# Row-sum kernel re-tiled from sixteen-row to fifteen-row blocks, with a separate eight-row remainder block for the tail

A Trainium2 kernel in Tile, reviewed for correctness before it was run.

## The reference

~~~python
import numpy as np
def setup_inputs():
    batch, seq, dim = 32, 512, 1024
    return {
        "x": np.random.randn(batch, seq, dim).astype(np.float32),
    }
def reference(x: np.ndarray) -> np.ndarray:
    return np.sum(x, axis=-1).astype(np.float32)
import numpy as _np_drawn
_drawn = setup_inputs
def setup_inputs():
    _np_drawn.random.seed(184264718)
    return _drawn()
~~~

## The kernel before

This version passed the check below.

~~~python
import copy
from contextlib import ExitStack
import concourse.bass as bass
import concourse.tile as tile
from concourse import bass_utils, mybir
from concourse._compat import with_exitstack
def issue_first_load_at_entry(nc):
    main, *rest = nc.main_func.blocks
    SP = mybir.EngineType.SP
    for block in rest:
        insts = list(block.instructions)
        at = next(
            (k for k, i in enumerate(insts) if isinstance(i, mybir.InstDMACopy) and i.engine == SP),
            None,
        )
        if at is None:
            continue
        load = insts.pop(at)
        assert not load.sync_info.on_wait
        block.instructions = insts
        entry = list(main.instructions)
        k = next(k for k, i in enumerate(entry) if isinstance(i, mybir.InstDrain) and i.engine == SP)
        main.instructions = entry[:k] + [load] + entry[k:]
        return
def order_waits(nc):
    def with_first(inst, names):
        waits = sorted(
            inst.sync_info.on_wait, key=lambda w: not (w.ant_name or "").startswith(names)
        )
        info = mybir.SyncInfo(on_wait=waits, on_update=inst.sync_info.on_update)
        return copy.replace(inst, sync_info=info)
    SP = mybir.EngineType.SP
    for block in nc.main_func.blocks:
        insts = list(block.instructions)
        for k, inst in enumerate(insts):
            if inst.sync_info is None or len(inst.sync_info.on_wait) < 2:
                continue
            if isinstance(inst, (mybir.InstActivation, mybir.InstCustomDveAnt)):
                insts[k] = with_first(inst, "DMA")
            elif isinstance(inst, mybir.InstDMACopy) and inst.engine == SP:
                insts[k] = with_first(inst, "DVE")
        block.instructions = insts
def wait_for_the_store_at_the_clear(nc):
    end = nc.main_func.blocks[-1]
    insts = list(end.instructions)
    stored = [
        i.sync_info.on_update[0].ant_name
        for b in nc.main_func.blocks
        for i in b.instructions
        if isinstance(i, mybir.InstDMACopy) and i.engine == mybir.EngineType.SP
    ][-1]
    at = next(
        k
        for k, i in enumerate(insts)
        if isinstance(i, mybir.InstDrain) and i.engine == mybir.EngineType.SP
    )
    info = insts[at].sync_info
    (wait,) = [w for w in info.on_wait if w.ant_name == stored]
    rest = [w for w in info.on_wait if w.ant_name != stored]
    insts[at] = copy.replace(
        insts[at], sync_info=mybir.SyncInfo(on_wait=rest, on_update=info.on_update)
    )
    clear = next(
        k
        for k, i in enumerate(insts)
        if i.engine == mybir.EngineType.Pool and isinstance(i, mybir.InstISA)
    )
    info = insts[clear].sync_info
    assert info is None or not (info.on_wait or info.on_update)
    insts[clear] = copy.replace(
        insts[clear], sync_info=mybir.SyncInfo(on_wait=[wait], on_update=[])
    )
    at = next(
        k
        for k in range(clear + 1, len(insts))
        if insts[k].engine == mybir.EngineType.Pool and isinstance(insts[k], mybir.InstEventSemaphore)
    )
    assert insts[at].sync_info.on_wait and "gather" in insts[at].sync_info.on_wait[0].ant_name
    met = insts.pop(at)
    insts.insert(clear, met)
    end.instructions = insts
@with_exitstack
def kernel_body(
    ctx: ExitStack,
    tc: tile.TileContext,
    x: bass.AP,
    out: bass.AP,
):
    nc = tc.nc
    nc.at_finalize(issue_first_load_at_entry)
    nc.at_finalize(order_waits)
    nc.at_finalize(wait_for_the_store_at_the_clear)
    fp32 = mybir.dt.float32
    P = 128
    batch, seq, dim = x.shape
    rows = batch * seq
    J = rows // P
    BIG = 16
    x_g = x.flatten_outer_dims().rearrange("(g p j) d -> g p j d", p=P, j=BIG)
    out_v = out.rearrange("b s -> (b s)").rearrange("(g p j) -> p g j", p=P, j=BIG)
    def rows_from(j, n):
        return x_g[j // BIG, :, j % BIG : j % BIG + n, :]
    last = J // BIG - 1
    FIRST = 7
    pieces = (536, 488)
    with (
        tc.tile_pool(name="in", bufs=3) as inpool,
        tc.tile_pool(name="unread", bufs=4, space=bass.MemoryType.PSUM) as upool,
        tc.tile_pool(name="stage", bufs=1) as stpool,
        tc.manual_schedule(),
    ):
        sums = stpool.tile([P, J], fp32)
        def vec(dst, src):
            return nc.vector.tensor_reduce(
                out=dst, in_=src, axis=mybir.AxisListType.X, op=mybir.AluOpType.add
            )
        def hold(inst, until, reason):
            tc.add_manual_dep(
                inst.ins,
                until.ins.name,
                mybir.DependencyInfo(mybir.DependencyClass.Sync, mybir.DependencyReason.DATA),
                reason=reason,
            )
        def halves(dst, src):
            n = src.shape[-1] // 2
            return nc.vector.tensor_tensor_reduce(
                out=src[:, :n],
                in0=src[:, :n],
                in1=src[:, n:],
                scale=1.0,
                scalar=0.0,
                op0=mybir.AluOpType.add,
                op1=mybir.AluOpType.add,
                accum_out=dst,
            )
        def act(dst, src, n):
            unread = upool.tile([P, dim], fp32)
            nc.scalar.activation(
                out=unread[:, :n],
                in_=src,
                func=mybir.ActivationFunctionType.Copy,
                accum_out=dst,
            )
        sums_of = []
        def rows(t, a, n, j, n_act, pairs=False):
            nv = n - n_act
            block = t[:, a * dim : (a + n) * dim].rearrange("p (n d) -> p n d", d=dim)
            load = nc.sync.dma_start(out=block, in_=rows_from(j, n))
            if pairs:
                for q in range(nv):
                    sums_of.append(halves(sums[:, j + q : j + q + 1], block[:, q, :]))
            else:
                sums_of.append(vec(sums[:, j : j + nv], block[:, :nv, :]))
            for q in range(nv, n):
                act(sums[:, j + q : j + q + 1], block[:, q, :], dim)
            return load
        def store(eng, g0, g1):
            return eng.dma_start(
                out=out_v[:, g0:g1],
                in_=sums[:, g0 * BIG : g1 * BIG].rearrange("p (g j) -> p g j", j=BIG),
            )
        j = last * BIG
        t = inpool.tile([P, BIG * dim + 4], fp32)
        rows(t, 0, FIRST, j, 0)
        first = sums_of[-1]
        for g in range(last):
            t = inpool.tile([P, BIG * dim + 4], fp32)
            if g < last - 1:
                load = rows(t, 0, BIG, g * BIG, 0)
            else:
                rows(t, 0, BIG, g * BIG, 7, pairs=True)
            if g == 1:
                hold(load, first, "no descriptors of later loads while the first ones start")
        t = inpool.tile([P, BIG * dim + 4], fp32)
        rows(t, FIRST, 6, j + FIRST, 2, pairs=True)
        two = rows(t, FIRST + 6, 2, j + FIRST + 6, 1, pairs=True)
        a = BIG - 1
        j += a
        c, width = pieces
        whole = t[:, a * dim + c : BIG * dim + 2]
        nc.vector.memset(whole[:, width + 1 :], 0.0)
        part = t[:, a * dim : a * dim + c]
        nc.sync.dma_start(out=part, in_=rows_from(j, 1)[:, 0, :c])
        nc.sync.dma_start(out=whole[:, 1 : width + 1], in_=rows_from(j, 1)[:, 0, c:])
        hold(store(nc.scalar, 0, last), two, "its packets come behind those of the loads")
        halves(whole[:, :1], part)
        halves(sums[:, j : j + 1], whole)
        store(nc.sync, last, last + 1)
_INS = ['x']
_OUTS = [((32, 512), 'float32')]
def kernel(**inputs):
    import numpy as _np
    import concourse.bacc as _bacc
    import concourse.tile as _tile
    from concourse import mybir as _mybir
    from concourse.bass_utils import run_bass_kernel_spmd as _run
    nc = _bacc.Bacc("TRN2", target_bir_lowering=False, num_devices=1)
    arrays, args = {}, []
    for name in _INS:
        a = _np.ascontiguousarray(inputs[name])
        if a.dtype.kind in "iu":
            a = a.astype(_np.int64)
        arrays[f"in_{name}_dram"] = a
        args.append(nc.dram_tensor(f"in_{name}_dram", a.shape, _mybir.dt.from_np(a.dtype), kind="ExternalInput").ap())
    for i, (shape, dtype) in enumerate(_OUTS):
        dt = _mybir.dt.from_np(_np.dtype(dtype))
        args.append(nc.dram_tensor(f"out_{i}_dram", shape, dt, kind="ExternalOutput").ap())
    with _tile.TileContext(nc) as tc:
        kernel_body(tc, *args)
    r = _run(nc, [arrays], core_ids=[0])
    got = tuple(r.results[0][f"out_{i}_dram"] for i in range(len(_OUTS)))
    return got[0]
~~~

## The change

The change splits the 128 rows held by each partition into eight blocks of fifteen rows and a remainder of eight. All large loads then have one size, the short opening load and its hold disappear, and the input tile shrinks to exactly 15 × 1024 floats. The remainder gets its own views of x and out, and is loaded as five rows, two rows and one row cut into two pieces, so that little work is left after the last byte arrives. The first 120 columns of sums are stored early from the scalar queue, and the last eight are stored at the end from sync.

~~~diff
--- before.py
+++ after.py
@@ -94,15 +94,19 @@
     P = 128
     batch, seq, dim = x.shape
     rows = batch * seq
     J = rows // P
-    BIG = 16
-    x_g = x.flatten_outer_dims().rearrange("(g p j) d -> g p j d", p=P, j=BIG)
-    out_v = out.rearrange("b s -> (b s)").rearrange("(g p j) -> p g j", p=P, j=BIG)
-    def rows_from(j, n):
-        return x_g[j // BIG, :, j % BIG : j % BIG + n, :]
-    last = J // BIG - 1
-    FIRST = 7
+    BIG = 15
+    blocks = J // BIG
+    REST = J - blocks * BIG
+    assert REST == 8
+    x_r = x.flatten_outer_dims()
+    cut = blocks * P * BIG
+    x_g = x_r[:cut, :].rearrange("(g p j) d -> g p j d", p=P, j=BIG)
+    x_e = x_r[cut:, :].rearrange("(p j) d -> p j d", p=P, j=REST)
+    out_r = out.rearrange("b s -> (b s)")
+    out_g = out_r[:cut].rearrange("(g p j) -> p g j", p=P, j=BIG)
+    out_e = out_r[cut:].rearrange("(p j) -> p j", p=P, j=REST)
     pieces = (536, 488)
     with (
         tc.tile_pool(name="in", bufs=3) as inpool,
         tc.tile_pool(name="unread", bufs=4, space=bass.MemoryType.PSUM) as upool,
@@ -140,53 +144,45 @@
                 in_=src,
                 func=mybir.ActivationFunctionType.Copy,
                 accum_out=dst,
             )
-        sums_of = []
-        def rows(t, a, n, j, n_act, pairs=False):
+        def rows(t, a, src, j, n_act, pairs=False):
+            n = src.shape[1]
             nv = n - n_act
             block = t[:, a * dim : (a + n) * dim].rearrange("p (n d) -> p n d", d=dim)
-            load = nc.sync.dma_start(out=block, in_=rows_from(j, n))
+            load = nc.sync.dma_start(out=block, in_=src)
             if pairs:
                 for q in range(nv):
-                    sums_of.append(halves(sums[:, j + q : j + q + 1], block[:, q, :]))
+                    halves(sums[:, j + q : j + q + 1], block[:, q, :])
             else:
-                sums_of.append(vec(sums[:, j : j + nv], block[:, :nv, :]))
+                vec(sums[:, j : j + nv], block[:, :nv, :])
             for q in range(nv, n):
                 act(sums[:, j + q : j + q + 1], block[:, q, :], dim)
             return load
-        def store(eng, g0, g1):
-            return eng.dma_start(
-                out=out_v[:, g0:g1],
-                in_=sums[:, g0 * BIG : g1 * BIG].rearrange("p (g j) -> p g j", j=BIG),
-            )
-        j = last * BIG
-        t = inpool.tile([P, BIG * dim + 4], fp32)
-        rows(t, 0, FIRST, j, 0)
-        first = sums_of[-1]
-        for g in range(last):
-            t = inpool.tile([P, BIG * dim + 4], fp32)
-            if g < last - 1:
-                load = rows(t, 0, BIG, g * BIG, 0)
+        for g in range(blocks):
+            t = inpool.tile([P, BIG * dim], fp32)
+            if g < blocks - 1:
+                rows(t, 0, x_g[g], g * BIG, 0)
             else:
-                rows(t, 0, BIG, g * BIG, 7, pairs=True)
-            if g == 1:
-                hold(load, first, "no descriptors of later loads while the first ones start")
-        t = inpool.tile([P, BIG * dim + 4], fp32)
-        rows(t, FIRST, 6, j + FIRST, 2, pairs=True)
-        two = rows(t, FIRST + 6, 2, j + FIRST + 6, 1, pairs=True)
-        a = BIG - 1
-        j += a
+                rows(t, 0, x_g[g], g * BIG, 6, pairs=True)
+        j = cut // P
+        t = inpool.tile([P, BIG * dim], fp32)
+        rows(t, 0, x_e[:, :5, :], j, 1, pairs=True)
+        two = rows(t, 5, x_e[:, 5:7, :], j + 5, 1, pairs=True)
         c, width = pieces
-        whole = t[:, a * dim + c : BIG * dim + 2]
+        a = 7
+        whole = t[:, a * dim + c : (a + 1) * dim + 2]
         nc.vector.memset(whole[:, width + 1 :], 0.0)
         part = t[:, a * dim : a * dim + c]
-        nc.sync.dma_start(out=part, in_=rows_from(j, 1)[:, 0, :c])
-        nc.sync.dma_start(out=whole[:, 1 : width + 1], in_=rows_from(j, 1)[:, 0, c:])
-        hold(store(nc.scalar, 0, last), two, "its packets come behind those of the loads")
+        nc.sync.dma_start(out=part, in_=x_e[:, a, :c])
+        nc.sync.dma_start(out=whole[:, 1 : width + 1], in_=x_e[:, a, c:])
+        early = nc.scalar.dma_start(
+            out=out_g, in_=sums[:, :j].rearrange("p (g j) -> p g j", j=BIG)
+        )
+        hold(early, two, "its packets come behind those of the loads")
         halves(whole[:, :1], part)
-        halves(sums[:, j : j + 1], whole)
-        store(nc.sync, last, last + 1)
+        halves(sums[:, j + a : j + a + 1], whole)
+        nc.sync.dma_start(out=out_e, in_=sums[:, j:])
 _INS = ['x']
 _OUTS = [((32, 512), 'float32')]
 def kernel(**inputs):
     import numpy as _np
~~~

## The check

The check is the build for the chip, then a run in the instruction-level simulator with its race detector on. The run must end, and the outputs must be finite and agree with the reference within bounds. The ways it can end:

A. it passes
B. a data race: two accesses to the same memory (SBUF, PSUM or DRAM) that nothing orders, a PSUM bank conflict among them
C. a semaphore race: a wait that different increments can meet, or an increment or clear that is not ordered with a wait and can change what the wait sees
D. deadlock or hang: instructions wait on each other for ever, whether the build finds the cycle, the simulator stops, or the run times out
E. NaN or inf turns up in an output or on the way
F. wrong values: finite, but they differ from the reference by more than the check allows
G. a read of memory that was never written or still holds another tile's data, or an access out of bounds
H. the build refuses the kernel: no space, an operand or instruction that the hardware rules do not allow, or a check of the builder such as low-precision accumulation
I. the chip stops the program with an error

## The review, before the run

**Indices.** rows = 16384, J = 128, blocks = 8, REST = 8, cut = 15360.
- `x_g` is [8,128,15,1024] and `x_e` is [128,8,1024].
- Row g·1920+p·15+j goes to sums[p, 15g+j] and leaves through `out_g`[p,g,j]. Its largest index is 127·15+7·1920+14 = 15359.
- `out_e` starts at 15360, so the two stores are disjoint in DRAM.
- Tail columns: halves 120–123, act 124, halves 125, act 126, and `sums[:, j + a : j + a + 1]` = 127. Each of the 128 columns is written exactly once.

**Tail geometry.** With a = 7:
- `part` is t[7168:7704] and `whole` is t[7704:8194], 490 wide.
- Element 0 is written by the accumulator of `halves(whole[:, :1], part)`. Elements 1–488 come from the load and element 489 from the memset.
- The halves are 268+268 and 245+245. No byte is read unwritten, and 8194 is below 15360, so dropping the "+4" is safe.

**Space.** Three tiles of 60 KiB plus 512 bytes of sums is less than before, and under the roughly 208 KiB the Trainium skill's SBUF page gives as usable. The PSUM pool is unchanged: four tiles of two banks, written only by ACT.

**Slots.** g0..g7 take slots 0,1,2,0,1,2,0,1, and the remainder takes slot 2 after g5.
- g5 is read only by one DVE reduce, since n_act is 0 for g < 7. The remainder's first load waits for that reduce, and the other three loads follow on the same SP queue.
- The memset now lands on column 8193, which g5's load did write; before, it was a column no load touched. It runs on DVE after the tail halves. Those wait on a load that itself waited for g5's reduce, so both the WAR and the WAW are ordered.

**Semaphores.** There are 14 DMAs in the same engine order as before: 12 loads on SP, one ACT store, one SP store. If the eight hardware lanes rotate in order, DMA 8–13 reuse the lanes of DMA 0–5.
- DMA 8–11 are issued after the reduce of g5, which follows the reduces of g0–g3, so every wait at 16 has been met.
- The early store waits for `two` and for g7's sums, past every use of lane 4 at 16. The last store comes after DMA 8's wait on g5.
- DVE still has 7 reduces, 9+4+1 halves, the memset and two final halves. ACT falls from 10 activations to 8.

**Removed hold.** It only delayed the third load. Loads 0–2 now fly together into three different slots on three lanes. DMA 3 waits for slot 0's reduce, and `order_waits` only permutes waits.

**Finalize hooks.**
- The first SP DMA is g0's load into a fresh slot, so `assert not load.sync_info.on_wait` holds.
- The last SP DMA is still the final store on a lane different from the early store's. The single match in `wait_for_the_store_at_the_clear` remains, and the early store's wait stays in the SP drain.

**Early store.** It reads sums[:, :120], while later writers touch 120–127 only. Its ACT and DVE producers are tracked dependencies. The [128,8,15] shapes match, and 60-byte runs are slow but legal.

**Same-engine read after write.** `whole[:, 0]` is written by one halves and read by the next. The Trainium skill's VectorE page says this needs a semaphore. Tile tracks the pair, and the code is unchanged here.

**Descriptors.** A 60 KiB run per partition over 128 partitions is far below the per-engine limit in the skill's DMA page.

**Numerics.** These are fp32 sums of 1024 normal values, with the same operations as before.

**Deadlock.** SP waits on DVE work that depends only on earlier loads. ACT's store follows all its activations. No cycle exists.

**Least trust:** the three finalize hooks, which depend on the exact shape of the emitted program. DMA count and order are unchanged, so they should match as before.

Chances: A 0.91, B 0.02, C 0.02, D 0.01, E 0.005, F 0.01, G 0.01, H 0.01, I 0.005.

Forecast: A

## The result

The version passed the check. It also gave the right result on a Trainium2 chip.

## Why

The version passed the check and gave the right result on the chip. No run with a part left out is shown, so the reasons below come from the code and the counts.

**Coverage of the sums.** With J = 128 and `BIG = 15`, there are 8 blocks and `REST` is 8, so `cut` is 15360. Block g, partition p, row j is row 1920g + 15p + j, and its sum sits in column 15g + j. The store through `out_g` uses the same formula, and `out_e` carries the remainder row 15360 + 8p + j. Columns 0–119 come from the blocks and 120–127 from the remainder calls and the final `halves(sums[:, j + a : j + a + 1], whole)`, each once. The fifteen-row pattern could not have carried the remainder, because it takes rows in multiples of 128 · 15 = 1920 and 1024 are left.

**The tail inside the smaller tile.** The tile lost its four spare columns, and `whole` is two columns wider than the data it closes. With `a = 7` it ends at column 8 · 1024 + 2 = 8194, inside 15360. Had `a = BIG - 1` been kept as the place of the last row in the tile, `whole` would have ended at 15362, two columns past the tile (not run). Element 0 of `whole` is the sum of `part`, elements 1–488 are loaded, and element 489 is the memset zero. Both calls to `halves` therefore split an even width, 536 and 490, and read only written bytes.

**Reuse of the input slots.** The pool has `bufs=3`. Blocks 0–7 take slots 0, 1, 2, 0, 1, 2, 0, 1, so the remainder takes the slot of block 5. That block has one reader, the reduce in `vec`, because `n_act` is 0 for every block but the last. The load of the first five remainder rows must wait for that reduce, and the three later loads follow it on the SP queue.

The memset now writes column 8193, which the load of block 5 had filled. It stands on the vector engine behind the tail `halves`, which wait for a load that itself waited for block 5's reduce. A memset placed at the top of the tail would need its own order against that older load and reduce. Tile tracks such pairs.

**The dropped hold.** `hold(load, first, ...)` delayed one early load for speed. Without it the first three loads run together into three different slots, and the fourth is still held by the reduce of block 0.

**The early store.** It reads `sums[:, :j]` with j = 120, and all later writers touch columns 120–127. Its producers on the vector and scalar engines are tracked. `hold(early, two, ...)` adds an order whose reason string speaks of packets behind those of the loads, not of data that the store reads.

**The finalize hooks.** There are still 12 loads on SP, then one store on the scalar queue and one on SP, in the same order as before. The first load goes into a fresh slot, so `assert not load.sync_info.on_wait` holds. The line `(wait,) = [w for w in info.on_wait if w.ant_name == stored]` needs exactly one match. A changed number of DMAs could have moved the last store to another semaphore, though the hook reads that name from the store itself. The pass shows that the hooks' assertions and the single match held.

**Not settled.** The emitted program is not shown, so the assignment of semaphores to DMAs is inferred from the count. Whether the new tiling is faster is not shown either.

## On a chip

The chip result is shown and right, so what a simulator pass leaves open is mostly timing: the VectorE page cited in the review reports stale reads measured on silicon when a vector instruction reads what the one just before it wrote, with no semaphore between them. The pair that meets on `whole[:, :1]` depends on the wait Tile puts there, and the emitted waits are not shown. How many chip runs were made is not shown.

## The review in hindsight

The forecast of A was right. The deciding steps were the row and column arithmetic, which gave every column one writer, and the slot count, which put the remainder behind block 5's single reduce.

The review also noticed that the memset moved from a column no load had touched to one an earlier load had filled, and it followed that order through the tail `halves`. Its count of 14 DMAs in the old order is what makes the untouched hooks believable. The step on semaphore lanes was rightly put as a condition, since the rotation is not shown. No real flaw stands out.

## What to carry to other kernels

When a block size changes, recount the remainder by itself: its rows, its columns of the result and its own output pattern, each written once. When padding is dropped from a tile, find every slice that ran past the data and give its new end as a number. A column that used to be private padding may become reused space, so ask again who wrote and read it last. Where hooks edit the finished program, compare the count and order of DMAs before and after.
